# A change to a kernel

A Trainium2 kernel in Tile. Each change is traced through the code before it is run; then its result is given, and at the end why.

## The inputs

From the reference program:

~~~python
D_MODEL = 2048
BATCH = 1
SEQ = 1024
DEPTH = 1
GRID_W = 64
PLE_DIM = 256
D_ATTN = 1024
N_HEADS = 8
N_KV_HEADS = 2
HEAD_DIM = D_ATTN // N_HEADS
ROPE_THETA = 10000.0
Q_BLOCK = 128
D_SSM = 1024
SSM_GROUP = 16
N_SSM_GROUPS = D_SSM // SSM_GROUP
SSM_STATE = 64
DT_MIN = 0.001
DT_MAX = 0.1
D_MIX = D_ATTN + D_SSM
D_KV = N_KV_HEADS * HEAD_DIM
IN_SPLITS = (D_ATTN, D_KV, D_KV, D_ATTN, D_SSM, D_SSM)
D_IN = sum(IN_SPLITS)
EPS = 1e-6
kernel_name = "hybrid_gqa_axialrope_bis5_block"
~~~

The reference program's inputs, by name, type and shape:

~~~text
x: float32 [1, 1024, 2048]
p: float32 [1, 1, 1024, 256]
norm_mix: float32 [1, 2048]
w_in: float32 [1, 2048, 4608]
q_norm: float32 [1, 128]
k_norm: float32 [1, 128]
ssm_a_re: float32 [1, 2, 64, 64]
ssm_a_im: float32 [1, 2, 64, 64]
ssm_log_dt: float32 [1, 2, 64]
ssm_b_re: float32 [1, 2, 64, 64, 16]
ssm_b_im: float32 [1, 2, 64, 64, 16]
ssm_c_re: float32 [1, 2, 64, 16, 64]
ssm_c_im: float32 [1, 2, 64, 16, 64]
ssm_d: float32 [1, 1024]
w_glu: float32 [1, 1024, 2048]
b_glu: float32 [1, 2048]
w_out: float32 [1, 2048, 2048]
norm_ple: float32 [1, 2048]
w_ple_gate: float32 [1, 2048, 2048]
w_ple_proj: float32 [1, 256, 2048]
norm_final: float32 [2048]
~~~

## The kernel

This version passes the check below. Parts that the changes do not touch are left out, as marked.

~~~python
import math
from contextlib import ExitStack
import concourse.bass as bass
import concourse.tile as tile
from concourse import mybir
from concourse.masks import make_identity
from concourse._compat import with_exitstack
F32 = mybir.dt.float32
F32R = mybir.dt.float32r
I32 = mybir.dt.int32
ALU = mybir.AluOpType
AF = mybir.ActivationFunctionType
AX = mybir.AxisListType
SEQ = 1024
DM = 2048
KD = 16
HD = 128
NH = 8
NKV = 2
REP = NH // NKV
NG = 64
T = 8
C = 128
EPS = 1e-6
MAGIC = 12582912.0
# ... lines 26 to 30 left out
NPA, NPB = 60, 48
P_G, P_AR, P_AI, P_RHO, P_C = 0, 24, 40, 56, 57
P_E, P_W = 0, 24
class Lazy:
    def __init__(self, make):
        self.make, self.t = make, None
    def get(self):
        if self.t is None:
            self.t = self.make()
        return self.t
    def __getitem__(self, idx):
        return Lazy(lambda: self.get()[idx])
def ssm_params(nc, pool, are, aim, ldt, sgn, prm_a, prm_b):
    ops = []
    def g(a):
        return a.get() if isinstance(a, Lazy) else a
    def new(dt=F32):
        return Lazy(lambda: pool.tile([128, NG], dt, name="sp", tag="sp", bufs=28))
    def pair():
        return Lazy(lambda: pool.tile([128, 2, NG], F32, name="sq", tag="sq", bufs=10))
    def tt(a, b, op, out=None, eng=nc.vector):
        out = new() if out is None else out
        ops.append(lambda: eng.tensor_tensor(g(out), g(a), g(b), op))
        return out
    def mul(a, b, out=None):
        return tt(a, b, ALU.mult, out)
    def ts(a, s1, op0, s2=None, op1=None, out=None):
        out = new() if out is None else out
        if s2 is None:
            ops.append(lambda: nc.vector.tensor_scalar(g(out), g(a), s1, None, op0))
        else:
            ops.append(lambda: nc.vector.tensor_scalar(g(out), g(a), s1, s2, op0, op1))
        return out
    def stt(a, s, b, op0, op1, out=None):
        out = new() if out is None else out
        ops.append(lambda: nc.vector.scalar_tensor_tensor(g(out), g(a), s, g(b), op0, op1))
        return out
    def rnd(a):
        return ts(ts(a, MAGIC, ALU.add), -MAGIC, ALU.add)
    def horner(x, coefs):
        acc = ts(x, coefs[-1], ALU.mult)
        for c in coefs[-2::-1]:
            acc = stt(acc, c, x, ALU.add, ALU.mult)
        return acc
    def pow2(n):
        t = ts(n, 127.0, ALU.add, 8388608.0, ALU.mult)
        i = new(I32)
        ops.append(lambda: nc.vector.tensor_copy(g(i), g(t)))
        return Lazy(lambda: g(i).bitcast(F32))
    def exp_parts(x):
        n = rnd(ts(x, 1.0 / math.log(2.0), ALU.mult))
        r = stt(n, -LN2_HI, x, ALU.mult, ALU.add)
        r = stt(n, -LN2_LO, r, ALU.mult, ALU.add)
        p = horner(r, [1.0 / math.factorial(k) for k in range(1, 9)])
        n1 = ts(n, -126.0, ALU.max, 127.0, ALU.min)
        n2 = ts(tt(n, n1, ALU.subtract), -126.0, ALU.max, 127.0, ALU.min)
        return p, pow2(n1), pow2(n2)
    def both(a):
        return Lazy(lambda: g(a)[:, None, :].to_broadcast((128, 2, NG)))
    def cmul(a, b, eng=nc.vector):
        t1 = tt(a, both(b[:, 0]), ALU.mult, pair(), eng)
        t2 = tt(a, both(b[:, 1]), ALU.mult, pair(), eng)
        out = pair()
        tt(t1[:, 0], t2[:, 1], ALU.subtract, out[:, 0], eng)
        tt(t1[:, 1], t2[:, 0], ALU.add, out[:, 1], eng)
        return out
    def cols(part, j, step):
        return Lazy(lambda: prm_b.get()[part, :, j : j + step + 1 : step].rearrange("p g r -> p r g"))
    def copy(out, a, eng=nc.vector):
        ops.append(lambda: eng.tensor_copy(g(out), g(a)))
    def power(re, im, k, rot):
        pl = nc.gpsimd
        n = 1 << k
        if k == 0:
            ops.append(lambda: pl.memset(prm_a[:, :, re], 1.0))
            ops.append(lambda: pl.memset(prm_a[:, :, im], 0.0))
            for c, r in ((re, 0), (im, 1)):
                copy(prm_a[:, :, c + 1], rot[:, r], pl)
            return
        sh = (128, NG, n)
        src = [prm_a[:, :, c : c + n] for c in (re, im)]
        dst = [prm_a[:, :, c + n : c + 2 * n] for c in (re, im)]
        t = [prm_a[:, :, P_G + n * i : P_G + n * i + n] for i in range(2)]
        by = [Lazy(lambda i=i: g(rot[:, i])[:, :, None].to_broadcast(sh)) for i in range(2)]
        for o, x, op in ((0, 0, ALU.subtract), (1, 1, ALU.add)):
            tt(src[0], by[x], ALU.mult, t[0], pl)
            tt(src[1], by[1 - x], ALU.mult, t[1], pl)
            tt(t[0], t[1], op, dst[o], pl)
    x = ts(ldt, -250.0, ALU.max, 150.0, ALU.min)
    p, f1, f2 = exp_parts(x)
    dt = mul(stt(p, 1.0, f1, ALU.add, ALU.mult), f2)
    lre = ts(are, -1e-4, ALU.min)
    xa = ts(mul(lre, dt), -250.0, ALU.max)
    p, f1, f2 = exp_parts(xa)
    f = mul(f1, f2)
    em1 = tt(mul(f, p), ts(f, -1.0, ALU.add), ALU.add)
    rho = ts(em1, 1.0, ALU.add)
    th = mul(aim, dt)
    k = rnd(ts(th, 1.0 / math.pi, ALU.mult))
    r = stt(k, -PI1, th, ALU.mult, ALU.add)
    r = stt(k, -PI2, r, ALU.mult, ALU.add)
    r = stt(k, -PI3, r, ALU.mult, ALU.add)
    half = ts(k, 0.5, ALU.mult)
    d = tt(half, rnd(half), ALU.subtract)
    sg1 = stt(d, -8.0, d, ALU.mult, ALU.mult)
    sg = ts(sg1, 1.0, ALU.add)
    w = mul(r, r)
    u = pair()
    q = horner(w, [(-1.0) ** j / math.factorial(2 * j + 1) for j in range(1, 7)])
    sn = mul(stt(q, 1.0, r, ALU.add, ALU.mult), sg, u[:, 1])
    cm = horner(w, [(-1.0) ** j / math.factorial(2 * j) for j in range(1, 8)])
    cm1 = tt(mul(cm, sg), sg1, ALU.add)
    cs = ts(cm1, 1.0, ALU.add, out=u[:, 0])
    ph = u
    for _ in range(3):
        ph = cmul(ph, ph)
    rot = pair()
    copy(rot[:, 0], ph[:, 0])
    ts(ph[:, 1], sgn, ALU.mult, out=rot[:, 1])
    conj = pair()
    copy(conj[:, 0], ph[:, 0])
    ts(ph[:, 1], -1.0, ALU.mult, out=conj[:, 1])
    pl = nc.gpsimd
    for j in range(7):
        if j < 4:
            power(P_AR, P_AI, j, rot)
        else:
            power(P_G + 8, P_G + 16, j - 4, rot)
        if j < 6:
            rot = cmul(rot, rot, pl)
    ops.append(lambda: pl.tensor_scalar(prm_a[:, :, P_G : P_G + 8], prm_a[:, :, P_G + 16 : P_G + 24], -1.0, None, ALU.mult))
    lam = pair()
    l1 = tt(mul(em1, cs), cm1, ALU.add)
    li = mul(rho, sn, lam[:, 1])
    mul(rho, cs, lam[:, 0])
    den = tt(mul(lre, lre), mul(aim, aim), ALU.add)
    rden = new()
    ops.append(lambda: nc.vector.reciprocal(g(rden), g(den)))
    mul(tt(mul(l1, lre), mul(li, aim), ALU.add), rden, prm_a[:, :, P_C + 1])
    mul(tt(mul(li, lre), mul(l1, aim), ALU.subtract), rden, prm_a[:, :, P_C + 2])
    ts(prm_a[:, :, P_C + 2], -1.0, ALU.mult, out=prm_a[:, :, P_C])
    rho2 = mul(rho, rho)
    rho4 = mul(rho2, rho2)
    mul(rho4, rho4, prm_a[:, :, P_RHO])
    ops.append("table a")
    e0 = pair()
    ops.append(lambda: nc.vector.memset(g(e0[:, 0]), 1.0))
    ops.append(lambda: nc.vector.memset(g(e0[:, 1]), 0.0))
    e = e0
    fw, bw = slice(0, 64), slice(64, 128)
    for n in range(T + 1):
        if n < T:
            for part, t in ((fw, T - 1 - n), (bw, n)):
                copy(cols(part, P_W + t, 8), e[part])
        if n > 0:
            c = cmul(e, conj)
            for part, t in ((fw, T - n), (bw, n - 1)):
                copy(cols(part, P_E + 8 + t, 8), c[part])
        if n < T:
            e = cmul(e, lam) if n else lam
    for a, b in ((P_E + 16, P_E), (P_W, P_W + 16), (P_W + 8, P_W + 8)):
        ops.append(lambda a=a, b=b: nc.vector.tensor_scalar(
            prm_b.get()[:, :, b : b + 8], prm_b.get()[:, :, a : a + 8], -1.0, None, ALU.mult))
    ops.append("table b")
    return ops
class Kernel:
    NBIG = 33
    BUFS = {
        "W": 2, "tab": 1, "E": 1, "WT": 1, "r1": 1, "r2": 1, "vr": 1, "z": 1,
        "tz": 2, "tq": 2, "zz": 1, "t4": 1,
    }
    XRAW = ("tz", "tq", "zz", "t4")
    CYCLE = ("W", "W", "tab", "E", "WT", "r1", "r2", "vr", "z")
    W_DMA, W_SPLIT = 4, 2
    SSM_PERIOD = 13
    def __init__(self, ctx, tc, ins, out):
        self.tc, self.nc, self.ctx = tc, tc.nc, ctx
        self.i, self.out = ins, out
        def pool(name, **kw):
            return ctx.enter_context(tc.tile_pool(name=name, **kw))
        self.const = pool("const", bufs=1)
        self.big = pool("big", bufs=self.NBIG)
        self.wp = pool("wp", bufs=4)
        self.sm = pool("sm", bufs=1)
        self.ps = pool("ps", bufs=1, space=bass.MemoryType.PSUM)
        self.dr = pool("dr", bufs=1, space=bass.MemoryType.DRAM)
        self.ncyc = 0
        self.bgs, self.fq, self.nt, self.paced = [], [], 0, False
    def bg(self, gen):
        self.bgs.append(gen)
    def tick(self):
        self.nt += 1
        for g in list(self.bgs):
            try:
                next(g)
            except StopIteration:
                self.bgs.remove(g)
        if self.fq and self.fq[0][0] <= self.nt and (not self.paced or self.nt % 5 != 4):
            self.fill(*self.fq.pop(0)[1:])
    def drain(self):
        while self.bgs or self.fq:
            self.tick()
    def b4(self, name, shape=(128, SEQ), dt=F32):
        return self.big.tile(list(shape), dt, name=name, tag="big")
    def t2k(self, tag, shape=(128, 512), dt=F32):
        pool = self.sm if tag in self.XRAW else self.sp
        return pool.tile(list(shape), dt, name=tag, tag=tag, bufs=self.BUFS[tag])
    def cyc(self, tags=CYCLE):
        self.ncyc += 1
        return self.t2k(tags[(self.ncyc - 1) % len(tags)])
    def psA(self, name):
        return self.ps.tile([128, SEQ], F32, name=name, tag="A", bufs=2)
    def psC(self, name, shape=(128, 512)):
        return self.ps.tile(list(shape), F32, name=name, tag="C", bufs=4)
    @staticmethod
    def half(h):
        return slice(512 * h, 512 * h + 512)
    def split(self, H, L, src, scale=None):
        nc = self.nc
        if scale is None:
            nc.scalar.copy(H, src)
            nc.vector.tensor_tensor(L, src, H.bitcast(F32), ALU.subtract)
        else:
            nc.scalar.activation(H, src, AF.Copy, scale=scale)
            nc.vector.scalar_tensor_tensor(L, src, scale, H.bitcast(F32), ALU.mult, ALU.subtract)
    def split_pool(self, H, L, src):
        nc = self.nc
        nc.gpsimd.tensor_copy(H, src)
        nc.gpsimd.tensor_tensor(L, src, H.bitcast(F32), ALU.subtract)
    def rsqrt(self, ss, n, out, ev=None):
        nc = self.nc
        m = ss.shape[-1]
        w = self.t2k("tq", (128, 3, NH * T))
        v, r, t = w[:, 0, :m], w[:, 1, :m], w[:, 2, :m]
        if ev is None:
            nc.vector.tensor_scalar(v, ss, 1.0 / n, EPS, ALU.mult, ALU.add)
        else:
            for j in range(0, m, T):
                nc.vector.scalar_tensor_tensor(v[:, j : j + T], ss[:, j : j + T], 1.0 / n, ev, ALU.mult, ALU.add)
        nc.scalar.activation(r, v, AF.Sqrt)
        nc.vector.reciprocal(r, r)
        nc.vector.tensor_tensor(t, r, r, ALU.mult)
        nc.vector.tensor_tensor(t, t, v, ALU.mult)
        nc.vector.tensor_scalar(t, t, -0.5, 1.5, ALU.mult, ALU.add)
        nc.vector.tensor_tensor(out, r, t, ALU.mult)
    def colsum(self, sqs):
        pc = self.psC("cs")
        for i, sq in enumerate(sqs):
            for b in range(4):
                c, s = 4 * i + b, slice(128 * b, 128 * b + 128)
                self.nc.tensor.matmul(pc[:, c : c + 1], sq[:, s], self.ones[:, 0:1], start=True, stop=True)
        return pc[:, 0 : 4 * len(sqs)]
    def spread(self, cols):
        dg = self.t2k("tq", (128, 4, 128))
        for b in range(4):
            self.nc.vector.tensor_scalar(dg[:, b], self.ident, cols[:, b : b + 1], None, ALU.mult)
        return dg.rearrange("p b c -> p (b c)")
    def rows(self, dg):
        pc = self.psC("bc")
        self.nc.tensor.matmul(pc, self.ones, dg, start=True, stop=True)
        return pc
    def w_plan(self):
        q = []
        def tile_(w, nk):
            q.extend((w[:, 128 * j : 128 * min(j + 4, nk)], min(4, nk - j)) for j in range(0, nk, 4))
        w_in = self.i["w_in"]
        first = self.order[:2]
        for j in range(4):
            for kind, n in first:
                q.append((w_in[self.COL[kind] + n, :, self.half(j)], 4))
        for kind, n in self.order[2:]:
            tile_(w_in[self.COL[kind] + n], KD)
        self.w_end = len(q)
        for _ in range(2):
            for n in range(16):
                tile_(self.i["w_gate"][n], 16)
                tile_(self.i["w_proj"][n], 2)
        self.wq = q
        self.w_raw, self.w_hl = [], []
        self.wi = 0
    def w_dma(self):
        src, k = self.wq[len(self.w_raw)]
        raw = self.wp.tile([128, 512], F32, name="wraw", tag="wraw", bufs=3)
        self.nc.sync.dma_start(raw[:, : k * 128], src)
        self.w_raw.append(raw)
    def w_split(self):
        n = len(self.w_hl)
        k = self.wq[n][1]
        H = self.wp.tile([128, 4, 128], F32R, name="wH", tag="wH", bufs=4)
        L = self.wp.tile([128, 4, 128], F32R, name="wL", tag="wL", bufs=4)
        self.split(H[:, :k], L[:, :k], self.w_raw[n].rearrange("p (k m) -> p k m", m=128)[:, :k])
        self.w_raw[n] = None
        self.w_hl.append((H, L))
    def w_next(self):
        n = self.wi
        while len(self.w_raw) < min(n + self.W_DMA + 1, self.w_end):
            while len(self.w_hl) < len(self.w_raw) - 2:
                self.w_split()
            self.w_dma()
        while len(self.w_hl) < min(n + self.W_SPLIT + 1, self.w_end):
            self.w_split()
        self.wi += 1
        r = self.w_hl[n]
        self.w_hl[n] = None
        return r
    def sw_plan(self):
        self.su = []
        for w, pairs, k0 in (
            (self.i["w_glu"], [(n, n + 8) for n in range(8)], 0),
            (self.i["w_out"], [(2 * m, 2 * m + 1) for m in range(8)], 0),
            (self.i["w_out"], [(2 * m, 2 * m + 1) for m in range(8)], 8),
        ):
            for pr in pairs:
                self.su.append([w[n][:, 128 * k : 128 * k + 512] for n in pr for k in (k0, k0 + 4)])
        self.sr, self.shl, self.sg = {}, {}, 0
    def sw_dma(self, u, blocks):
        if u < len(self.su):
            for j in blocks:
                r = self.bk.tile([128, 512], F32, name="sraw", tag="sraw", bufs=6)
                self.nc.sync.dma_start(r, self.su[u][j])
                self.sr[u, j] = r
    def sw_sum(self, u, o, a, b, op):
        if o not in self.sr and isinstance(o[1], str):
            self.sr[o] = self.wp.tile([128, 512], F32, name="wraw", tag="wraw", bufs=3)
        eng = self.nc.vector if 18 <= u < 23 else self.nc.gpsimd
        eng.tensor_tensor(self.sr[o], self.sr[a], self.sr[b], op)
    def sw_prep(self, g):
        u, i = divmod(g, 7)
        if u >= len(self.su):
            return
        A11, A12, A21, A22, S1, S2 = ((u, j) for j in (0, 1, 2, 3, "s1", "s2"))
        src = (A11, A12, S2, A11, S1, A12, A22)[i]
        H = self.wp.tile([128, 4, 128], F32R, name="wH", tag="wH", bufs=4)
        L = self.wp.tile([128, 4, 128], F32R, name="wL", tag="wL", bufs=4)
        raw = self.sr[src].rearrange("p (k m) -> p k m", m=128)
        hp = self.ps.tile([128, 4, 128], F32, name="hp", tag="A", bufs=2)
# ... lines 367 to 370 left out
        if i == 0:
            self.sw_sum(u, S1, A21, A22, ALU.add)
            self.sw_sum(u, S2, S1, A11, ALU.subtract)
        elif i == 1:
            self.sw_sum(u, A11, A11, A21, ALU.subtract)
            del self.sr[A21]
        elif i == 2:
            self.sw_sum(u, A12, A12, S2, ALU.subtract)
            del self.sr[S2]
        elif i == 3:
            del self.sr[A11]
            self.sw_dma(u + 1, (0, 1))
        elif i == 4:
            del self.sr[S1]
        elif i == 5:
            del self.sr[A12]
            self.sw_dma(u + 1, (2, 3))
        else:
            del self.sr[A22]
    def sw_next(self):
        g = self.sg
        self.sg += 1
        for j in range(g, g + 4):
            if j not in self.shl:
                self.sw_prep(j)
        return self.shl.pop(g)
    def consts(self):
        nc, c = self.nc, self.const
        self.vec = c.tile([128, 80], F32, name="vec")
        nc.sync.dma_start(self.vec, self.i["vec"])
        self.g_mix = self.vec[:, 0:16]
        self.g_ple = self.vec[:, 16:32]
        self.g_fin = self.vec[:, 32:48]
        self.b_glu = self.vec[:, 48:64]
        self.g_q = self.vec[:, 64:65]
        self.g_k = self.vec[:, 65:66]
        self.ident = c.tile([128, 128], F32, name="ident")
        make_identity(nc, self.ident)
        self.ones = c.tile([128, 128], F32, name="ones")
        nc.gpsimd.memset(self.ones, 1.0)
        self.dT = c.tile([64, NG], F32, name="dT")
        self.rope_t = c.tile([128, 2, 64], F32, name="rope_t")
        self.Bm = []
        for j in range(2):
            t = c.tile([128, 2, 2, 48], F32, name=f"Bm{j}")
            nc.gpsimd.memset(t, 0.0)
            self.Bm.append(t)
        self.rq = c.tile([128, NH * T], F32, name="rq")
        self.rqs = c.tile([128, NH * T], F32, name="rqs")
        self.rk = c.tile([128, T], F32, name="rk")
        self.ev = c.tile([128, T], F32, name="ev")
        self.xsq = c.tile([128, SEQ], F32, name="xsq")
    def scratch(self):
        def d(name, shape=(128, SEQ)):
            return self.dr.tile(list(shape), F32, name=name)
        self.d_u = [d(f"d_u{n}", (T, 128, C)) for n in range(8)]
        self.d_y = [d(f"d_y{n}", (T, 128, C)) for n in range(8)]
        self.d_ga = [d(f"d_ga{n}") for n in range(8)]
        self.d_gs = [d(f"d_gs{n}") for n in range(8)]
        self.d_q = [d(f"d_q{n}") for n in range(NH)]
        self.d_k = [d(f"d_k{n}") for n in range(NKV)]
        self.d_v = [d(f"d_v{n}") for n in range(NKV)]
        self.d_o = [d(f"d_o{n}") for n in range(NH)]
        self.d_y2 = [d(f"d_y2_{n}") for n in range(8)]
        self.d_ms = [d(f"d_ms{n}") for n in range(8)]
        self.d_p = [d(f"d_p{n}") for n in range(KD)]
        self.d_h = [d(f"d_h{n}") for n in range(KD)]
        self.d_t = [[d(f"d_t{s}_{k}", (2, 128, SEQ)) for k in range(4)] for s in range(3)]
        self.d_pa = d("d_pa", (128, NG, NPA))
        self.d_pb = d("d_pb", (128, NG, NPB))
    def x_dma(self, k):
        if k >= KD:
            return
        xt = self.xp.tile([128, SEQ], F32, name="xraw", tag="xraw", bufs=5)
        for s in [self.half(0), self.half(1)] if k == 0 else [slice(0, SEQ)]:
            self.nc.sync.dma_start(xt[:, s], self.i["xT"][k][:, s])
        self.xraw.append(xt)
    def x_split(self, k):
        H = self.b4(f"hH{k}", dt=F32R)
        L = self.b4(f"hL{k}", dt=F32R)
        self.hH.append(H)
        self.hL.append(L)
        for s in [self.half(0), self.half(1)] if k == 0 else [slice(0, SEQ)]:
            self.split(H[:, s], L[:, s], self.xraw[k][:, s], self.g_mix[:, k : k + 1])
    def x_sq(self, k):
        nc = self.nc
        xt = self.xraw[k]
        self.xraw[k] = None
        if k == 0:
            nc.scalar.activation(self.xsq, xt, AF.Square)
            return
        sq = self.xp.tile([128, SEQ], F32, name="xq", tag="xq", bufs=2)
        nc.scalar.activation(sq, xt, AF.Square)
        nc.vector.tensor_tensor(self.xsq, self.xsq, sq, ALU.add)
    def x_rstd(self):
        self.rstd = self.xsq
        pc = self.colsum([self.xsq[:, self.half(h)] for h in range(2)])
        yield
        self.rsqrt(pc, DM, self.rk)
        self.nc.vector.tensor_scalar(self.ev, pc, EPS / DM, EPS * EPS, ALU.mult, ALU.add)
        dg = [self.spread(self.rk[:, 4 * h : 4 * h + 4]) for h in range(2)]
        for _ in range(4):
            yield
        for h in range(2):
            r = self.rows(dg[h])
            self.nc.vector.tensor_copy(self.xsq[:, self.half(h)], r)
        yield
    def mm_k(self, ps, w, kk, k):
        nc = self.nc
        H, L = w
        rH, rL = self.hH[k], self.hL[k]
        for h in range(2):
            s = self.half(h)
            nc.tensor.matmul(ps[h], H[:, kk, :], rH[:, s], start=(k == 0), stop=False)
            nc.tensor.matmul(ps[h], H[:, kk, :], rL[:, s], start=False, stop=False)
        for h in range(2):
            nc.tensor.matmul(ps[h], L[:, kk, :], rH[:, self.half(h)], start=False, stop=(k == KD - 1))
    def psA2(self, name):
        t = self.psA(name)
        return [t[:, 0:512], t[:, 512:1024]]
    def inproj(self, kind, n, ps=None):
        ps = self.psA2(f"z{kind}{n}") if ps is None else ps
        for k in range(KD):
            if k % 4 == 0:
                w = self.w_next()
            self.mm_k(ps, w, k % 4, k)
            self.tick()
        self.bg(getattr(self, "fin_" + kind)(n, ps))
    def evac(self, ps, h):
        z = self.t2k("tz")
        self.nc.vector.tensor_tensor(z, ps[h], self.rstd[:, self.half(h)], ALU.mult)
        return z, self.half(h)
    def fin_u(self, j, ps):
        for h in range(2):
            z, s = self.evac(ps, h)
            yield
            self.nc.sync.dma_start(
                self.d_u[j][4 * h : 4 * h + 4].rearrange("t f c -> f t c"), z.rearrange("p (t c) -> p t c", t=4)
            )
    def fin_gate(self, dst, ps):
        for h in range(2):
            z, s = self.evac(ps, h)
            self.nc.scalar.activation(z, z, AF.Silu)
            yield
            yield
            self.nc.sync.dma_start(dst[:, s], z)
    def fin_ga(self, j, ps):
        return self.fin_gate(self.d_ga[j], ps)
    def fin_gs(self, j, ps):
        return self.fin_gate(self.d_gs[j], ps)
    def fin_v(self, j, ps):
        nc = self.nc
        zs = [self.evac(ps, h) for h in range(2)]
        for _ in range(8):
            yield
        os_ = []
        for z, s in zs:
            pc = self.psC("vtr")
            for b in range(4):
                nc.tensor.transpose(pc[:, 128 * b : 128 * b + 128], z[:, 128 * b : 128 * b + 128], self.ident)
            o = self.t2k("tq")
            nc.scalar.copy(o, pc)
            os_.append((o, s))
            yield
        for o, s in os_:
            yield
            nc.sync.dma_start(self.d_v[j][:, s], o)
    def rope_ap(self, which, p, h):
        n = p.stop - p.start
        if p.start < 64:
            return self.rope_t[p, which, 0:16][:, None, :, None].to_broadcast((n, 4, 16, 8))
        a = self.rope_t[p, which, 32 * h : 32 * h + 32].rearrange("p (t j) -> p t j", t=4)
        return a[:, :, None, :].to_broadcast((n, 4, 16, 8))
    def rope(self, z, dst):
        nc = self.nc
        def v4(a):
            return a.rearrange("p (t b j) -> p t b j", t=4, j=8)
        t2 = self.t2k("t4", (128, SEQ))
        for a in range(4):
            b = a ^ 1
            nc.sync.dma_start(t2[32 * b : 32 * b + 32], z[32 * a : 32 * a + 32])
        for _ in range(4):
            yield
        for h in range(2):
            s = self.half(h)
            for p in (slice(0, 64), slice(64, 128)):
                nc.vector.tensor_tensor(v4(t2[p, s]), v4(t2[p, s]), self.rope_ap(1, p, h), ALU.mult)
                nc.vector.tensor_tensor(v4(z[p, s]), v4(z[p, s]), self.rope_ap(0, p, h), ALU.mult)
                yield
            nc.vector.tensor_tensor(z[:, s], z[:, s], t2[:, s], ALU.add)
        yield
        yield
        nc.sync.dma_start(dst, z)
    def evac_qk(self, ps, g):
        nc = self.nc
        z = self.t2k("zz", (128, SEQ))
        sq = [self.t2k("tq") for _ in range(2)]
        for h in range(2):
            nc.scalar.activation(z[:, self.half(h)], ps[h], AF.Copy, scale=g)
        for h in range(2):
            nc.scalar.activation(sq[h], ps[h], AF.Square)
        return z, sq
    def fin_q(self, j, ps):
        nc = self.nc
        z, sq = self.evac_qk(ps, self.g_q)
        yield
        yield
        thread = self.rope(z, self.d_q[j])
        for _ in range(7):
            next(thread)
            yield
        pc = self.colsum(sq)
        next(thread)
        yield
        nc.vector.tensor_copy(self.rq[:, T * j : T * j + T], pc)
        yield from thread
        if j == NH - 1:
            self.rsqrt(self.rq, HD, self.rqs, self.ev)
            nc.vector.tensor_scalar(self.rqs, self.rqs, HD ** -0.5, None, ALU.mult)
            nc.vector.tensor_scalar(self.rq, self.rqs, -1.0, None, ALU.mult)
    def fin_k(self, j, ps):
        nc = self.nc
        z, sq = self.evac_qk(ps, self.g_k)
        for _ in range(7):
            yield
        pc = self.colsum(sq)
        yield
        self.rsqrt(pc, HD, self.rk, self.ev)
        dg = [self.spread(self.rk[:, 4 * h : 4 * h + 4]) for h in range(2)]
        for _ in range(9):
            yield
        for h in range(2):
            s = self.half(h)
            nc.vector.tensor_tensor(z[:, s], self.rows(dg[h]), z[:, s], ALU.mult)
            yield
        yield
        yield from self.rope(z, self.d_k[j])
    def params(self, pool):
        nc = self.nc
        src = {}
        for k in ("a_re", "a_im", "ldt"):
            src[k] = pool.tile([128, NG], F32, name=k)
            nc.sync.dma_start(src[k], self.i[k])
        nc.sync.dma_start(self.dT[32:48], self.i["dT"])
        nc.sync.dma_start(self.rope_t, self.i["rope"])
        sgn = pool.tile([128, 1], F32, name="sgn")
        nc.gpsimd.memset(sgn[0:64], 1.0)
        nc.gpsimd.memset(sgn[64:128], -1.0)
        def table(cols):
            return pool.tile([128, NG, cols], F32, name="prm", tag="prm", bufs=1)
# ... lines 621 to 635 left out
    def ssm_load(self, b):
        sm, nc = self.sp, self.nc
        gs = slice(2 * b, 2 * b + 2)
        pa = sm.tile([128, 2, NPA], F32, name="pa", tag="pa", bufs=2)
        nc.sync.dma_start(pa, self.d_pa[:, gs])
        pb = sm.tile([128, 2, NPB], F32, name="pb", tag="pb", bufs=2)
        nc.sync.dma_start(pb, self.d_pb[:, gs])
        bc = sm.tile([128, 2, 4, 16], F32, name="bc", tag="bc", bufs=2)
        nc.sync.dma_start(bc, self.i["bc"][:, gs])
        return pa, pb, bc
    def ssm_outer(self, dst, xr, xi, p1, p2):
        gp = self.nc.gpsimd
        tmp = self.sp.tile([128, 2, 16, 16], F32, name="ot", tag="ot", bufs=1)
        d = dst.rearrange("p g r (t h) -> p g (r t) h", h=16)
        sh = (128, 2, 16, 16)
        for out, x, pw in ((d, xr, p1), (tmp, xi, p2)):
            gp.tensor_tensor(out, x[:, :, None, :].to_broadcast(sh), pw[:, :, :, None].to_broadcast(sh), ALU.mult)
        gp.tensor_tensor(d, d, tmp, ALU.add)
    def ssm_E(self, b, pa, pb, bc):
        nc, gp, sm = self.nc, self.nc.gpsimd, self.sp
        bb = sm.tile([128, 2, 2, 16], F32, name="bb", tag="bb", bufs=1)
        bt = sm.tile([128, 2, 2, 16], F32, name="bt", tag="ot", bufs=1)
# ... lines 658 to 670 left out
        E = self.t2k("E", (128, 2, 2, 128))
        self.ssm_outer(E, bb[:, :, 0], bb[:, :, 1], pb[:, :, P_E + 8 : P_E + 24], pb[:, :, P_E : P_E + 16])
        return E
    def ssm_W(self, b, pa, pb, bc):
        sm, nc = self.sp, self.nc
        W = self.t2k("W", (128, 2, 2, 128))
# ... lines 677 to 685 left out
        d0 = sm.tile([128, 2, C], F32, name="d0", tag="d0", bufs=1)
# ... lines 687 to 689 left out
    def ssm_WT(self, E):
        nc = self.nc
        tr = self.psC("etr", (128, 2, 2, 128))
        for ri in range(2):
            for g in range(2):
                nc.tensor.transpose(tr[:, ri, g, :], E[:, g, ri, :], self.ident)
        WT = self.t2k("WT", (128, 2, 2, 128))
        nc.scalar.copy(WT, tr)
        return WT
    def ssm_U(self, b):
        U = self.sp.tile([128, 2, C], F32, name="U", tag="U", bufs=2)
        j, g0 = b // 4, (b % 4) * 32
        for g in range(2):
            self.nc.sync.dma_start(U[:, g, :], self.d_u[j][:, g0 + 16 * g : g0 + 16 * g + 16, :])
        return U
    def ssm(self):
# ... lines 706 to 710 left out
        E = self.ssm_E(0, *ld[0])
        Wn = self.ssm_W(0, *ld[0])
        U = self.ssm_U(0)
        for _ in range(9):
            yield
        WT = self.ssm_WT(E)
# ... lines 717 to 719 left out
        def f(a):
            return a.rearrange("p g c -> p (g c)")
        def f4(a):
            return a.rearrange("p r (g c) -> p r g c", c=C)
        for b in range(nb):
# ... lines 725 to 727 left out
            V = self.psC("V", sh)
# ... lines 729 to 744 left out
            N = 2 * C
# ... lines 746 to 760 left out
            k0 = sm.tile([16, 2, 16], F32, name="k0", tag="k0", bufs=1)
# ... lines 762 to 766 left out
            ks = sm.tile([48, 2, T, 16], F32, name="ks", tag="ks", bufs=1)
# ... lines 768 to 770 left out
            if b + 1 < nb:
                E = self.ssm_E(b + 1, *ld[(b + 1) % 2])
# ... lines 773 to 777 left out
            S = self.t2k("vr", sh)
# ... lines 779 to 784 left out
            kd = self.dr.tile([16, 2, 240], F32, name="kd", tag="kd", bufs=3)
# ... lines 786 to 790 left out
            M = sm.tile([128, 2, 128], F32, name="M", tag="M", bufs=1)
# ... lines 792 to 801 left out
            if b + 1 < nb:
                WT = self.ssm_WT(E)
# ... lines 804 to 808 left out
            Y = self.psC("Y", (128, 2, C))
# ... lines 810 to 815 left out
            ys = sm.tile([128, 2, C], F32, name="ys", tag="ys", bufs=1)
# ... lines 817 to 822 left out
            if b + 1 < nb:
                U = Un
    def load_split(self, name, src, raw, pool=False):
        H, L = self.b4(name + "H", dt=F32R), self.b4(name + "L", dt=F32R)
# ... lines 827 to 837 left out
    def load_ga(self, h):
        ga = self.b4(f"ga{h}")
        self.nc.sync.dma_start(ga, self.d_ga[h])
        self.att[f"ga{h}"] = ga
    def attn_scores(self, b):
# ... lines 843 to 846 left out
        S = self.psA(f"S{h}_{t}")
# ... lines 848 to 856 left out
        mx = sm.tile([128, 4], F32, name="mx", tag="mx", bufs=6)
        return S, mx, col
    def attn_max(self, S, mx, col):
        nc = self.nc
        nc.vector.reduce_max(mx[:, 0:1], S, axis=AX.X)
        nc.vector.tensor_tensor(mx[:, 1:2], mx[:, 0:1], self.rq[:, col : col + 1], ALU.mult)
    def attn_exp(self, S, mx, col):
        P = self.b4(f"P{col}")
        self.nc.scalar.activation(
            P, S, AF.Exp, bias=mx[:, 1:2], scale=self.rqs[:, col : col + 1], accum_out=mx[:, 2:3]
        )
        return P, mx
    def attn_norm(self, P, mx):
        nc = self.nc
        nc.scalar.activation(P[:, 512:1024], P[:, 512:1024], AF.Copy, scale=mx[:, 3:4])
        nc.vector.tensor_scalar(P[:, 0:512], P[:, 0:512], mx[:, 3:4], None, ALU.mult)
    def attn_tr(self, P, PT, bi):
        nc = self.nc
        for hf in range(2):
            pc = self.psC("ptr", (128, 4, 128))
            for b in range(4):
                nc.tensor.transpose(pc[:, b], P[:, 512 * hf + 128 * b : 512 * hf + 128 * b + 128], self.ident)
            H, L = PT[hf]
            o = slice(128 * bi, 128 * bi + 128)
            nc.scalar.copy(H[:, :, o], pc)
            nc.vector.tensor_tensor(L[:, :, o], pc, H[:, :, o].bitcast(F32), ALU.subtract)
    def attn_pv(self, o, PT, h, hf):
        nc = self.nc
        vH, vL = self.att[f"v{h // REP}"]
        H, L = PT[hf]
        for k in range(4):
            kt = 4 * hf + k
            ks = slice(128 * kt, 128 * kt + 128)
            nc.tensor.matmul(o, vH[:, ks], H[:, k], start=(kt == 0), stop=False)
            nc.tensor.matmul(o, vH[:, ks], L[:, k], start=False, stop=False)
            nc.tensor.matmul(o, vL[:, ks], H[:, k], start=False, stop=(kt == 7))
    def attn_first(self):
        yield
        yield
        yield
        yield from self.load_split("k0", self.d_k[0], "zz")
        yield from self.load_split("q0", self.d_q[0], "t4")
        yield from self.load_split("v0", self.d_v[0], "zz")
        self.load_ga(0)
    def attn_next(self, h):
        if h % REP == 0:
            yield from self.load_split(f"k{h // REP}", self.d_k[h // REP], "zz", True)
            yield from self.load_split(f"v{h // REP}", self.d_v[h // REP], "t4", True)
        yield from self.load_split(f"q{h}", self.d_q[h], "zz" if h % 2 else "t4", True)
        self.load_ga(h)
    def attention(self):
        nc = self.nc
        NB = NH * T
        P, PT = {}, {}
        for b in range(NB + 4):
            if b < NB:
                h, t = b // T, b % T
                if t == 1 and h + 1 < NH:
                    self.bg(self.attn_next(h + 1))
                st = self.attn_scores(b)
            if 1 <= b <= NB:
                pm = P[b - 1]
                nc.vector.reciprocal(pm[1][:, 3:4], pm[1][:, 2:3])
            if b < NB:
                self.attn_max(*st)
            self.tick()
            c = b - 2
            if 0 <= c < NB:
                if c % 2 == 0:
                    PT[c // 2] = [
                        (self.b4("PTH", (128, 4, 256), F32R), self.b4("PTL", (128, 4, 256), F32R)) for _ in range(2)
                    ]
                self.attn_tr(P.pop(c)[0], PT[c // 2], c % 2)
            if 1 <= b <= NB:
                self.attn_norm(*P[b - 1])
            if b < NB:
                P[b] = self.attn_exp(*st)
            yield b
            c = b - 4
            if c >= 0:
                h, pr = c // T, (c % T) // 2
                if c % 2 == 0:
                    self.o_ps = self.psC("pv", (128, 256))
                self.attn_pv(self.o_ps, PT[c // 2], h, c % 2)
                if c % 2 == 1:
                    del PT[c // 2]
                    ga = self.att[f"ga{h}"]
                    s = slice(256 * pr, 256 * pr + 256)
                    nc.vector.tensor_tensor(ga[:, s], self.o_ps, ga[:, s], ALU.mult)
                    if pr == 3:
                        nc.sync.dma_start(self.d_o[h], ga)
            self.tick()
    def hl(self, name):
        return self.b4(name, (128, 2, 512), F32R)
    def put(self, X, key, src, gain=None, pool=False, wait=6):
        x = self.hl("st")
        self.nc.sync.dma_start(x[:, 1].bitcast(F32), src)
        self.fq.append((self.nt + wait, X, key, x, gain, pool))
    def fill(self, X, key, x, gain, pool):
        if pool:
            self.split_pool(x[:, 0], x[:, 1], x[:, 1].bitcast(F32))
        else:
            self.split(x[:, 0], x[:, 1], x[:, 1].bitcast(F32), gain)
        X[key] = (x[:, 0], x[:, 1])
    def y_prep(self, js, tiles):
        nc = self.nc
        for t, j in zip(tiles, js):
            nc.sync.dma_start(t.rearrange("p (t c) -> p t c", t=8), self.d_y[j].rearrange("t f c -> f t c"))
        for _ in range(5):
            yield
        for t in tiles:
            nc.scalar.activation(t, t, AF.Gelu_apprx_tanh)
        yield
        yield
        for t, j in zip(tiles, js):
            nc.sync.dma_start(self.d_y2[j][:, 0:512], t[:, 512:1024])
            nc.sync.dma_start(self.d_y2[j][:, 512:1024], t[:, 0:512])
    def t_make(self, s, src, four, k_wait, lag):
        gp = self.nc.gpsimd
        def src_parts(a, n):
            return [a] if n == 1 else [a[:, self.half(0)], a[:, self.half(1)]]
        for k in range(4):
            two = four()
            for i in range(2):
                for t, s_ in zip(two[i], src_parts(src[k + 4 * i], len(two[i]))):
                    self.nc.sync.dma_start(t, s_)
            b = [x for p in two for t in p for x in ([t] if len(p) == 2 else [t[:, self.half(0)], t[:, self.half(1)]])]
            for _ in range(k_wait):
                yield
            gp.tensor_tensor(b[0], b[1], b[0], ALU.subtract)
            yield
            gp.tensor_tensor(b[1], b[3], b[1], ALU.subtract)
            yield
            gp.tensor_tensor(b[3], b[3], b[0], ALU.subtract)
            yield
            gp.tensor_tensor(b[2], b[2], b[3], ALU.subtract)
            for _ in range(lag):
                yield
            for i in range(2):
                for t, d_ in zip(two[i], src_parts(self.d_t[s][k][i], len(two[i]))):
                    self.nc.sync.dma_start(d_, t)
    def four_cyc(self):
        return [[self.cyc(), self.cyc()] for _ in range(2)]
    def four_sm(self):
        return [[self.t2k(tag, (128, SEQ))] for tag in ("zz", "t4")]
# ... lines 1002 to 1015 left out
    def unit(self, X, thread, nxt, hook):
        nc = self.nc
        for i in range(7):
            H, L = self.sw_next()
# ... lines 1020 to 1030 left out
            if i == 3 and nxt is not None:
                next(nxt)
            hook(i)
    def later(self, n, *dmas):
        for _ in range(n):
            yield
        for dst, src in dmas:
            self.nc.sync.dma_start(dst, src)
    def u_glu(self, n):
# ... lines 1040 to 1042 left out
        def v(x):
            return x.rearrange("p (t c) -> p t c", t=4)
        def rev(x):
            return v(x)[:, ::-1, :]
        gs = self.bk.tile([128, SEQ], F32, name="cx", tag="cx", bufs=4)
        nc.sync.dma_start(gs, self.d_gs[n])
        ps = yield
        u1 = self.t2k("tz")
        nc.scalar.copy(u1, ps)
        ps = yield
# ... lines 1053 to 1055 left out
        ps = yield
        nc.vector.tensor_tensor(u1, ps, u1, ALU.add)
        ps = yield
        u2 = self.t2k("tz")
        nc.vector.tensor_tensor(u2, ps, u1, ALU.add)
        ps = yield
# ... lines 1062 to 1064 left out
        def half_1():
            yield
            nc.scalar.activation(g1, g1, AF.Sigmoid, bias=bg)
            yield
            nc.gpsimd.tensor_tensor(v(g1), v(g1), rev(gs[:, h1]), ALU.mult)
            for _ in range(5):
                yield
            nc.vector.tensor_tensor(v(gs[:, h1]), rev(u1), rev(g1), ALU.mult)
        def half_0():
            yield
            nc.scalar.activation(u2, u2, AF.Sigmoid, bias=bg)
            yield
            yield
            nc.vector.tensor_tensor(v(gs[:, h0]), rev(v0), rev(u2), ALU.mult)
            for _ in range(5):
                yield
            nc.sync.dma_start(self.d_ms[n], gs)
        self.bg(half_1())
        ps = yield
        nc.vector.tensor_tensor(u1, ps, u1, ALU.add)
        ps = yield
# ... lines 1086 to 1088 left out
    def u_out(self, m, src, dst, sq):
# ... lines 1090 to 1092 left out
        for j in range(2):
            t = self.bk.tile([128, SEQ], F32, name="cx", tag="cx", bufs=4)
            nc.sync.dma_start(t, src[2 * m + j])
            r.append(t)
        def add(x, h, u):
            nc.gpsimd.tensor_tensor(x[:, h], x[:, h], u, ALU.add)
        def done(x, h, ps):
            self.bg(close(x, h, ps))
# ... lines 1101 to 1116 left out
        ps = yield
# ... lines 1118 to 1120 left out
        ps = yield
        done(r[0], h0, ps)
        ps = yield
        nc.vector.tensor_tensor(u1, ps, u1, ALU.add)
        ps = yield
# ... lines 1126 to 1129 left out
        ps = yield
# ... lines 1131 to 1133 left out
        ps = yield
        done(r[0], h1, ps)
        self.bg(self.later(8, (dst[2 * m], r[0])))
        ps = yield
# ... lines 1138 to 1140 left out
    def mm_half(self, ps, nk, xs, each=None):
        nc = self.nc
        for k in range(nk):
            if k % 4 == 0:
                H, L = self.w_next()
# ... lines 1146 to 1156 left out
    def h_rstd(self):
        for _ in range(3):
            yield
        pc = self.colsum([self.xsq[:, self.half(h)] for h in range(2)])
        yield
        self.rsqrt(pc, DM, self.rk[:, 0:8])
        dg = [self.spread(self.rk[:, 4 * h : 4 * h + 4]) for h in range(2)]
        for _ in range(4):
            yield
        for h in range(2):
            self.nc.scalar.copy(self.xsq[:, self.half(h)], self.rows(dg[h]))
# ... lines 1168 to 1224 left out
    def p_load(self, hf, pT):
        raw = []
        for k in range(2):
            t = self.bk.tile([128, 512], F32, name="cx", tag="cx", bufs=4)
# ... lines 1229 to 1232 left out
        for k in range(2):
            H, L = (self.bk.tile([128, 512], F32R, name="sraw", tag="sraw", bufs=6) for _ in range(2))
# ... lines 1235 to 1237 left out
    def put_h(self, hg, hf, ks, wait=4):
        for k in ks:
            self.put(hg, k, self.d_h[k][:, self.half(hf)], self.g_ple[:, k : k + 1], wait=wait)
    def gate(self, hf, hg, nhg):
# ... lines 1242 to 1246 left out
        for n in range(16):
# ... lines 1248 to 1250 left out
            ho = self.bk.tile([128, 512], F32, name="cx", tag="cx", bufs=4)
# ... lines 1252 to 1255 left out
                self.put_h(nhg, 1, range(3 * n - 36, 3 * n - 33))
            if hf == 0 and n == 15:
                self.mm_half(pg, 16, hg, lambda k: k < 15 and self.put_h(nhg, 1, [9 + k // 2], wait=3))
            else:
                self.mm_half(pg, 16, hg)
            pp = self.psC("pp")
            self.mm_half(pp, 2, pT)
            hs.append(hp[:, n % 2])
            self.bg(self.fin_g(hf, n, pg, pp, ho, hs[n], acc))
        if hf == 1:
            self.drain()
        self.bg(self.finish(hf, hs, acc))
    def back(self, X):
        xT = [self.i["xT"][n] for n in range(KD)]
        stages = [
            (self.d_y2, self.u_glu),
            (self.d_o, lambda m: self.u_out(m, xT, self.d_p, False)),
            (self.d_ms, lambda m: self.u_out(m, self.d_p, self.d_h, True)),
        ]
        hg = {}
        self.paced = True
        units = [(s, u, stages[s][1](u)) for s in range(3) for u in range(8)]
        next(units[0][2])
        nX = {}
        for n, (s, u, thread) in enumerate(units):
            def hook(i):
                if n == 0 and i == 0:
                    self.put_product(X, 6, 0, self.d_y2)
                if u < 7:
                    if u == 6 and i == 6:
                        if s < 2:
                            self.put_product(nX, 0, s + 1, stages[s + 1][0])
                        else:
                            self.w_end = len(self.wq)
                            self.w_dma()
                            self.put_h(hg, 0, range(5))
                elif s < 2:
                    if i < 6:
                        self.put_product(nX, i + 1, s + 1, stages[s + 1][0], wait=8, share=True)
                else:
                    if i < 2:
                        if i == 1:
                            self.w_dma()
                            self.w_dma()
                        self.put_h(hg, 0, range(5 + 4 * i, 9 + 4 * i), wait=8)
                    elif i == 2:
                        self.put_h(hg, 0, [13], wait=8)
                    elif i == 5:
                        for _ in range(2):
                            self.w_split()
            if u == 1 and s < 2:
                self.bg(self.t_make(s + 1, stages[s + 1][0], self.four_sm, 14, 8))
            self.unit(X, thread, units[n + 1][2] if n + 1 < len(units) else None, hook)
            if u == 7:
                X, nX = nX, {}
        self.paced = False
        while self.bgs:
            self.tick()
        self.put_h(hg, 0, [14, 15], wait=3)
        nhg = {}
        self.gate(0, hg, nhg)
        self.gate(1, nhg, None)
    COL = {"q": 0, "k": 8, "v": 10, "ga": 12, "u": 20, "gs": 28}
    order = [("u", j) for j in range(8)]
    for _a, _b in zip(
        [("k", 0), ("k", 1), ("v", 0), ("v", 1)] + [("q", j) for j in range(NH)],
        [("ga", j) for j in range(8)] + [("gs", j) for j in range(4)],
    ):
        order += [_a, _b]
    order += [("gs", j) for j in range(4, 8)]
    def run(self):
        self.hH, self.hL, self.xraw, self.att = [], [], [], {}
        self.consts()
        self.scratch()
        self.w_plan()
        self.sw_plan()
        first = [self.psA2("zf0"), self.psA2("zf1")]
        xpool = self.tc.tile_pool(name="xp", bufs=1)
        self.xp = xpool.__enter__()
        self.w_dma()
        self.x_dma(0)
        self.w_dma()
        self.x_dma(1)
        self.x_dma(2)
        self.x_dma(3)
        self.w_split()
        self.x_split(0)
        self.w_split()
        self.x_split(1)
        self.x_sq(0)
        for k in range(KD):
            if k % 4 == 0:
                w = [self.w_next(), self.w_next()]
            for n in range(2):
                self.mm_k(first[n], w[n], k % 4, k)
            self.x_dma(k + 4)
            if k + 2 < KD:
                self.x_split(k + 2)
            if k + 1 < KD:
                self.x_sq(k + 1)
        xpool.__exit__(None, None, None)
        prm_pool = self.tc.tile_pool(name="prm", bufs=1)
        pool = prm_pool.__enter__()
        params = self.params(pool)
        next(params)
        third = [self.psC("zt0"), self.psC("zt1")]
        kind, j = self.order[2]
        for k in range(KD):
            if k % 4 == 0:
                w = self.w_next()
            self.mm_k(third, w, k % 4, k)
            if k == 10:
                self.bg(params)
            if k == 1:
                self.bg(self.x_rstd())
            if k == 8:
                for n in range(2):
                    self.bg(getattr(self, "fin_" + self.order[n][0])(self.order[n][1], first[n]))
            self.tick()
        self.bg(getattr(self, "fin_" + kind)(j, third))
        for i, (kind, j) in enumerate(self.order[3:]):
            if i == 5:
                assert params not in self.bgs
                prm_pool.__exit__(None, None, None)
                ssm_pool = self.tc.tile_pool(name="ssm", bufs=1)
                self.sp = ssm_pool.__enter__()
                self.ssm_gen = self.ssm()
                self.bg(self.ssm_gen)
            if i == len(self.order) - 4:
                assert self.ssm_gen not in self.bgs
                self.bg(self.attn_first())
                self.bg(self.y_prep((6, 7), [self.b4("y6"), self.b4("y7")]))
            elif i >= len(self.order) - 7:
                m = 2 * (i - len(self.order) + 7)
                self.bg(self.y_prep((m, m + 1), [self.t2k("zz", (128, SEQ)), self.t2k("t4", (128, SEQ))]))
            self.inproj(kind, j)
        self.drain()
        X = {}
        NB = NH * T
        for b in self.attention():
            if b == 3:
                tm = self.t_make(0, self.d_y2, self.four_cyc, 4, 4)
                self.bg(tm)
            elif b == NB - 6:
                assert tm not in self.bgs
                ssm_pool.__exit__(None, None, None)
                self.bk = self.ctx.enter_context(self.tc.tile_pool(name="bk", bufs=1))
                self.put_product(X, 0, 0, self.d_y2, pool=True, wait=2)
                self.sw_dma(0, range(4))
            elif b == NB - 4 or b == NB - 2:
                self.put_product(X, (b - NB + 6) // 2, 0, self.d_y2, pool=True, wait=2)
            elif b == NB:
                self.put_product(X, 3, 0, self.d_y2, wait=2)
            elif b == NB + 1:
                self.put_product(X, 4, 0, self.d_y2, wait=2)
            elif b == NB + 2:
                self.sw_prep(0)
            elif b == NB + 3:
                self.sw_prep(1)
        self.put_product(X, 5, 0, self.d_y2, wait=6)
        self.back(X)
        self.drain()
@with_exitstack
def kernel_body(ctx: ExitStack, tc: tile.TileContext, ins: dict, out: bass.AP):
    with tc.manual_schedule():
        Kernel(ctx, tc, ins, out).run()
def layout(inputs):
    import numpy as np
    a = {k: np.asarray(v) for k, v in inputs.items()}
    def tok(m):
        d = m.shape[-1]
        return m.reshape(C, T, d).transpose(2, 1, 0).reshape(d // 128, 128, SEQ)
    def w(m):
        k, n = m.shape
        return m.reshape(k // 128, 128, n // 128, 128).transpose(2, 1, 0, 3).reshape(n // 128, 128, k)
    def vec(v):
        return v.reshape(-1, 128).T
    def st(m):
        return m.transpose(0, 2, 1).reshape(128, NG)
    r = {}
    r["xT"] = tok(a["x"][0])
    r["pT"] = tok(a["p"][0, 0])
    r["w_in"] = w(a["w_in"][0])
    r["w_glu"] = w(a["w_glu"][0])
    r["w_out"] = w(a["w_out"][0])
    r["w_gate"] = w(a["w_ple_gate"][0])
    r["w_proj"] = w(a["w_ple_proj"][0])
    r["vec"] = np.concatenate(
        [
            vec(a["norm_mix"][0]),
            vec(a["norm_ple"][0]),
            vec(a["norm_final"]),
            vec(a["b_glu"][0]),
            vec(a["q_norm"][0]),
            vec(a["k_norm"][0]),
            np.zeros((128, 14), np.float32),
        ],
        axis=1,
    )
    r["dT"] = a["ssm_d"][0].reshape(NG, 16).T
    r["a_re"] = st(a["ssm_a_re"][0])
    r["a_im"] = st(a["ssm_a_im"][0])
    r["ldt"] = np.repeat(a["ssm_log_dt"][0][:, None, :], 64, axis=1).reshape(128, NG)
    b = lambda m: m.transpose(0, 2, 1, 3).reshape(128, NG, 16)
    c = lambda m: m.transpose(0, 3, 1, 2).reshape(128, NG, 16)
    r["bc"] = np.stack(
        [b(a["ssm_b_re"][0]), b(a["ssm_b_im"][0]), c(a["ssm_c_re"][0]), c(a["ssm_c_im"][0])], axis=2
    )
    inv = 10000.0 ** (-np.arange(32, dtype=np.float64) / 32)
    row = np.zeros((32, 64))
    row[:, :16] = inv[:, None] * np.arange(16)[None, :]
    colp = inv[:, None] * (np.arange(8)[:, None] + 8 * np.arange(8)[None, :]).reshape(1, 64)
    ang = np.concatenate([row, row, colp, colp], axis=0)
    sg = np.repeat(np.array([-1.0, 1.0, -1.0, 1.0]), 32)[:, None]
    r["rope"] = np.stack([np.cos(ang), np.sin(ang) * sg], axis=1).astype(np.float32)
    return {k: np.ascontiguousarray(v) for k, v in r.items()}
def unlayout(o):
    import numpy as np
    return np.ascontiguousarray(o.reshape(DM, T, C).transpose(2, 1, 0).reshape(1, SEQ, DM))
_INS = ["xT", "pT", "w_in", "w_glu", "w_out", "w_gate", "w_proj", "vec", "dT", "a_re", "a_im", "ldt", "bc", "rope"]
def kernel(**inputs):
    import concourse.bacc as _bacc
    import concourse.tile as _tile
    from concourse import mybir as _mybir
    from concourse.bass_utils import run_bass_kernel_spmd as _run
    laid = layout(inputs)
    nc = _bacc.Bacc("TRN2", target_bir_lowering=False, num_devices=1)
    arrays, aps = {}, {}
    for name in _INS:
        arr = laid[name]
        arrays[f"in_{name}_dram"] = arr
        aps[name] = nc.dram_tensor(
            f"in_{name}_dram", arr.shape, _mybir.dt.from_np(arr.dtype), kind="ExternalInput"
        ).ap()
    out = nc.dram_tensor("out_0_dram", (KD, 128, SEQ), _mybir.dt.float32, kind="ExternalOutput").ap()
    with _tile.TileContext(nc) as tc:
        kernel_body(tc, aps, out)
    r = _run(nc, [arrays], core_ids=[0])
    return unlayout(r.results[0]["out_0_dram"])
~~~

## The check

Each version is built for the chip and then run in the instruction-level simulator with its race detector on. The run must end, and the outputs must be finite and agree with the reference within bounds. A version can fail by a data race, a semaphore race, a deadlock, NaN or inf, wrong values, a read of memory that it has not written, or a refusal by the build. The simulator fills memory that was never written with NaN and refuses most reads of bytes that still belong to an earlier tile. Tile gives a tile its slot at its first write; tiles of one tag take their slots in the order in which the code first writes them, while other ready work may be reordered; a deadlock over slots is found when the kernel is built.

## Change 1, to the kernel above

~~~diff
--- before.py
+++ after.py
@@ -201,7 +201,7 @@
     }
     XRAW = ("tz", "tq", "zz", "t4")
     CYCLE = ("W", "W", "tab", "E", "WT", "r1", "r2", "vr", "z")
-    W_DMA, W_SPLIT = 4, 2
+    W_DMA, W_SPLIT = 5, 3
     SSM_PERIOD = 13
     def __init__(self, ctx, tc, ins, out):
         self.tc, self.nc, self.ctx = tc, tc.nc, ctx
@@ -488,13 +488,15 @@
     def psA2(self, name):
         t = self.psA(name)
         return [t[:, 0:512], t[:, 512:1024]]
-    def inproj(self, kind, n, ps=None):
+    def inproj(self, kind, n, ps=None, at=()):
         ps = self.psA2(f"z{kind}{n}") if ps is None else ps
         for k in range(KD):
             if k % 4 == 0:
                 w = self.w_next()
             self.mm_k(ps, w, k % 4, k)
             self.tick()
+            if k in at:
+                next(at[k])
         self.bg(getattr(self, "fin_" + kind)(n, ps))
     def evac(self, ps, h):
         z = self.t2k("tz")
@@ -1373,6 +1375,7 @@
                     self.bg(getattr(self, "fin_" + self.order[n][0])(self.order[n][1], first[n]))
             self.tick()
         self.bg(getattr(self, "fin_" + kind)(j, third))
+        attn = self.attention()
         for i, (kind, j) in enumerate(self.order[3:]):
             if i == 5:
                 assert params not in self.bgs
@@ -1388,11 +1391,11 @@
             elif i >= len(self.order) - 7:
                 m = 2 * (i - len(self.order) + 7)
                 self.bg(self.y_prep((m, m + 1), [self.t2k("zz", (128, SEQ)), self.t2k("t4", (128, SEQ))]))
-            self.inproj(kind, j)
+            self.inproj(kind, j, at={13: attn} if i == len(self.order) - 4 else {})
         self.drain()
         X = {}
         NB = NH * T
-        for b in self.attention():
+        for b in attn:
             if b == 3:
                 tm = self.t_make(0, self.d_y2, self.four_cyc, 4, 4)
                 self.bg(tm)
~~~

### Trace

1. The hunks, in order.
   - `W_DMA, W_SPLIT` go from 4, 2 to 5, 3. This touches tags `wraw` (bufs=3), `wH` and `wL` (bufs=4 each), and the look-ahead in `w_next`.
   - `inproj` gains `at`. After the tick of trip k it may call `next(at[k])`.
   - `attn = self.attention()` is created before the loop over `order[3:]`. A generator body does not run until its first `next`.
   - The last `inproj` receives `{13: attn}`, which touches tags `A` and `big`, `mx`, and the `att` entries.
   - The later loop iterates `attn` instead of a new generator, so it begins at b=1.

2. Raw look-ahead at the start. `run` does two `w_dma` and two `w_split` before the loop, so `w_raw`=2 and `w_hl`=2.
   - `w_next()` with n=0 fills raw up to min(6, w_end). Raws 2, 3 and 4 are issued with no split, since the inner test is 2 < 0, 2 < 1, 2 < 2.
   - At `w_raw`=5 the test is 2 < 3, so split 2 runs, and then raw 5 is issued.
   - Raw 3 reuses the slot of raw 0 (split done), raw 4 that of raw 1 (done), and raw 5 that of raw 2 (just split).
   - The inner `while len(self.w_hl) < len(self.w_raw) - 2` keeps three raws sufficient at depth 5, so the question of a `wraw` overrun closes there.

3. Split look-ahead, first call. After the raws, `while len(self.w_hl) < min(n + self.W_SPLIT + 1, self.w_end)` has bound 4. Split 3 runs. `wH` tiles 0, 1, 2 and 3 now hold all four slots.

4. Split look-ahead, second call. The first loop reads `w = [self.w_next(), self.w_next()]`, so n=1 comes before any `mm_k`.
   - Raw bound 7: the test 4 < 4 is false, and raw 6 goes into the slot of raw 3, already split.
   - Split bound is 1+3+1 = 5, so split 4 is traced. Its first write is `nc.scalar.copy(H, src)` into a fifth `wH` tile, which needs the slot of tile 0.
   - Before the change the bound was 4, so four tiles were enough for the pair.

5. Can tile 0 be released without anything that follows split 4? Its matmul readers are `self.mm_k(first[n], w[n], k % 4, k)` with n=0 and k=0, 1, 2, 3, all later in the code. At k=2 `mm_k` reads `self.hH[2]` and `self.hL[2]`.
   - `self.x_split(0)` and `self.x_split(1)` ran before the loop. `self.x_split(k + 2)` for k=0 writes hH2, and it comes after both `w_next` calls.
   - `x_split` goes through `split` with a scale, so H is `nc.scalar.activation` on ScalarE and L is on VectorE.
   - `split` of weight tile 4 is `nc.scalar.copy` on ScalarE and `tensor_tensor` on VectorE, both earlier in the code.

6. The resulting cycle: the ScalarE copy for tile 4 waits for the release of tile 0. That release waits for the TensorE matmuls of k=2 and k=3, which wait for hH2 and hH3. Those are written by ScalarE activations behind the copy. The Trainium skill's PSUM page states that the ScalarE queue is strict FIFO, so the activations cannot pass it.

7. Could the builder move `x_split(2)` ahead of the blocked copy, since `big` is another tag and that work is ready? The body runs under `with tc.manual_schedule():`, whose name indicates that the written order is kept. Its code is not printed, so this remains the one escape. With reordering, the cycle would dissolve, because TensorE itself never waits for tile 4 before k=8.

8. A middle trip with single calls: `third` and every `inproj` call `w_next` once per four k. Call n leaves tiles n to n+3 live, and tile n+3 takes the slot of n-1, whose matmuls are already traced. Four slots fit. Only the paired loop oversubscribes, again at k=4: n=3 splits tile 6 into the slot of tile 2 before its matmuls.

9. The early attention step. At trip 13 of the last `inproj`, 14 ticks have run since `attn_first` was queued.
   - `attn_scores(0)` needs the q0 and k0 entries. The yields of `load_split` are left out, so this count cannot be closed.
   - Tag `big`: 28 of the 32 hH/hL tiles have had their last read traced. With the spare slot that leaves 29, against at most y6, y7, six halves, ga0 and P0 = 10. Space holds.
   - Tag `A`: the last `inproj` holds one slot. S0 takes the one of gs6, whose `fin_gate` has evacuated it.
   - `rqs` is written in `fin_q` for j=7, five `inproj` earlier in `order`, so it is ready.

10. Resuming `attn`: the generator continues after `yield 0`, c=-4 skips, a tick runs, and b=1 follows. The tests b==3 and b==NB-6 still occur. No step is lost.

11. Weighing: the first fault met is the fifth `wH` tile in the paired loop, at the very start of the program. It blocks ScalarE ahead of the activations that its own release depends on. The attention move shows no fault in the printed lines. The forecast is a deadlock over slots, found at the build, with the scheduler's freedom under `manual_schedule` as the only doubt.

Verdict before the run: it deadlocks (chance of passing: 8 in 100).

### Result

The version deadlocked.

~~~text
DeadlockException: Deadlock detected!
Tile wH_263 (needed by I-265, InstTensorCopy from kernel.py::251) is waiting for a slot of tag 'wH' (without tag= or offset=, a tile's tag is its name) of pool 'wp' (bufs=4); all of that tag's slots are held by wH_226, wH_236, wH_251, wH_257.
Tile xraw_321 (needed by I-322, InstDMACopy from kernel.py::446) is waiting for a slot of tag 'xraw' (without tag= or offset=, a tile's tag is its name) of pool 'xp' (bufs=5); all of that tag's slots are held by xraw_220, xraw_222, xraw_224, xraw_279, xraw_300.
If the tiles on a line above must be live at the same time, raise bufs= for their tag or give some of them another tag.
  line 1494, in kernel: with _tile.TileContext(nc) as tc:
~~~

## Trying a fix

Steps 4 to 6 found it: `wH_263` is split 4, and `wH_226`, `wH_236`, `wH_251`, `wH_257` are tiles 0 to 3. `xraw_321` is x6, waiting for x1, whose `x_sq(1)` sits behind the blocked copy. The paired loop needs depth 2.

~~~diff
--- before.py
+++ after.py
@@ -1346,4 +1346,5 @@
         self.x_split(1)
         self.x_sq(0)
+        self.W_SPLIT -= 1
         for k in range(KD):
             if k % 4 == 0:
@@ -1357,4 +1358,5 @@
                 self.x_sq(k + 1)
         xpool.__exit__(None, None, None)
+        self.W_SPLIT += 1
         prm_pool = self.tc.tile_pool(name="prm", bufs=1)
         pool = prm_pool.__enter__()
~~~

In the paired loop an odd call n leaves tiles n-1 to n+2 live, four in all; the inner test of the raw loop also stops at split n+2. From call 8 on, depth 3 reuses only tiles whose matmuls are traced. No bytes are added. The doubt left is the early attention step: whether `att` holds k0 and q0 at trip 13 depends on the left-out yields of `load_split`. Chance of passing: 72 in 100.

The patched version passed the check.

The run confirms that depth 2 in the paired loop removes the slot cycle, and that depth 3 from call 8 on passes; the patched version was not run on a chip. The patch cures the fault. It gives up the third step of split look-ahead for calls 0 to 7 only; `W_DMA` = 5 holds there too. The attention step at trip 13 passes unchanged. Neither hunk was run alone. The gate phase also calls `w_next` at depth 3, through `mm_half`, whose lines are partly left out; there the passing run, not the printed code, carries the claim about slots.

## Why change 1 failed

The message gives the rule: a tile waits while all slots of its tag are held. The written order then decides, because the oldest tile's release needs work written behind the waiting copy on the same engine. Before the change, the split bound of 4 at call n=1 protected these lines: the pair filled the four slots, and the next split came after the matmuls of k=0 to 3.

On a chip. The build stops while the instructions are being ordered, so no program exists and nothing reaches a chip.

The trace in hindsight. The forecast was right. Steps 4 to 6 decided it, and the counts they rest on hold: raw bounds 6 and 7, and split bounds 4 and 5. By the printed code the repeat at n=3 with tile 6, in step 8, holds too.

Step 7 rested on the name `manual_schedule`; the result settles that the builder did not move the x splits past the copy. Step 9 left the `load_split` yields open. The patched version keeps the early attention step at trip 13 and passes, so the entries it needs were there in that run. The trace did not foresee the `xraw` line, which is a consequence of the same block. No second fault showed.

To carry over. When a look-ahead depth over a slot-limited tag is raised, count the live tiles at every call site, above all where two calls precede the first use. If the count exceeds bufs, check whether the release of the oldest tile needs, directly or through other engines or slots, work written behind the new tile's first write on the engine that makes that write.
